# A change to a kernel

A Trainium2 kernel in raw Bass. Each change is traced through the code before it is run; then its result is given, and at the end why.

## The inputs

From the reference program:

~~~python
D_MODEL = 1024
BATCH = 1
SEQ = 256
DEPTH = 2
GROUP_WIDTH = D_MODEL // 4
N_GROUPS = 5
MIX_WIDTH = N_GROUPS * GROUP_WIDTH
POOL_WINDOWS = (2, 4, 8, 16)
POOL_CH = GROUP_WIDTH // len(POOL_WINDOWS)
CONV_WIDTH = 31
SHORT_CONV_WIDTH = 3
DIFF_HEADS = 4
DIFF_HEAD_DIM = GROUP_WIDTH // (2 * DIFF_HEADS)
MEM_HEADS = 4
MEM_HEAD_DIM = GROUP_WIDTH // MEM_HEADS
N_MEM = 256
Q_BLOCK = 128
PEER_HEADS = 8
PEER_N_KEYS = 128
PEER_N_EXPERTS = PEER_N_KEYS * PEER_N_KEYS
PEER_TOPK = 16
PEER_QUERY_DIM = 256
PEER_HALF = PEER_QUERY_DIM // 2
PEER_CHUNK = 128
EPS = 1e-6
IN_COLS = 10 * GROUP_WIDTH
IN_SPLITS = (GROUP_WIDTH, 3 * GROUP_WIDTH, 6 * GROUP_WIDTH, 9 * GROUP_WIDTH)
CHUNK = 64
N_MIXERS = 2
CONV_WIDTH_2 = 4
D_RNN = D_MODEL
LRU_BLOCKS = 8
LRU_BLOCK_W = D_RNN // LRU_BLOCKS
RG_C = 8.0
GDN_HEAD_DIM = 128
GDN_HEADS = max(4, D_MODEL // GDN_HEAD_DIM)
GDN_DK = GDN_HEAD_DIM
GDN_DV = GDN_HEAD_DIM
GDN_HK = GDN_HEADS * GDN_DK
GDN_HV = GDN_HEADS * GDN_DV
def setup_inputs(seed=0):
    out = dict(first_inputs(seed))
    for name, value in second_inputs(seed + 1).items():
        if name != "x":
            out[name + "_2"] = value
    return out
def setup_inputs(seed=0):
    import zlib
    import numpy as np
    out = dict(_drawn_inputs(seed))
    spreads = {}
    factors = {'conv_ln_g': 4.605,
     'conv_ln_b': 5.542,
     'diff_qk_norm': 3.674,
     'diff_subln': 5.76,
     'mem_norm': 3.932,
     'mem_qk_norm': 4.085,
     'norm_ffn': 7.346,
     'ada_b_2': 2.859,
     'norm_g_2': 7.913,
     'final_g_2': 8.646,
     'lru_conv_b_2': 8.0,
     'lru_gate_b_2': 24.492,
     'gdn_onorm_g_2': 32.459}
    for name, (base, spread) in spreads.items():
        noise = np.random.default_rng([zlib.crc32(name.encode()), seed]).standard_normal(out[name].shape)
        drawn = base * np.exp(spread * noise) if base else spread * noise
        out[name] = jnp.asarray(drawn.astype(out[name].dtype))
    for name, factor in factors.items():
        out[name] = (out[name] * factor).astype(out[name].dtype)
    return out
~~~

## The kernel

This version passes the check below. Parts that the changes do not touch are left out, as marked.

~~~python
import numpy as np
import concourse.bass as bass
from concourse import mybir
from contextlib import ExitStack
F32 = mybir.dt.float32
U32 = mybir.dt.uint32
F32R = mybir.dt.float32r
BF16 = mybir.dt.bfloat16
ALU = mybir.AluOpType
ACT = mybir.ActivationFunctionType
AX_X = mybir.AxisListType.X
P = 128
D = 1024
KD = D // P
T = 256
NT = T // P
LAYERS = 2
GW = 256
GT = GW // P
NGROUPS = 5
NIN = 20
NPROJ = 24
KMIX = NGROUPS * GT
TAPS = 31
SHORT = 3
DH = 32
MH = 64
HEADS = 4
PH = 8
NK = 128
TOPK = 16
SLOTS = PH * TOPK
HALF = TOPK // 2
NCAND = TOPK + (TOPK - 1) * HALF
EPS = 1e-6
WSLOTS = 4
WSIZE = KMIX * P
SPLITS = 3
XN_AT = NK * T - KD * T
NEG = -3.4028235e38
POOL_WINDOWS = (2, 4, 8, 16)
PADC = TAPS // 2
PADP = 8
HC = 128
C_NMIX, C_NMEM, C_NFFN, C_GROUP = 0, 8, 16, 24
C_CONV = 34
C_SCONV = C_CONV + GT * TAPS
C_LNG = C_SCONV + GT * SHORT
C_LNB = C_LNG + GT
C_QG = C_LNB + GT
C_PSCALE = C_QG + 4
C_SUBLN = C_PSCALE + GT
C_LINIT = C_SUBLN + 1
C_LAM = C_LINIT + 2
C_POOLW = C_LAM + 4 * DH
C_PW = C_POOLW + GT * P
NPAR = C_PW + GT * GW
K_ONES, K_IDENT, K_IOTA, K_BD32, K_BD64, K_EPS = 0, 128, 256, 384, 388, 390
K_EPS_DH, K_EPS_MH = 391, 392
NCONST = 394
K_COND = NCONST
NKEEP = K_COND + 2 * 24
X_INV, X_DIST = 0, GT * T
NXC = X_DIST + NT * T
HOTS = 3
G_BANKS = 2
ORDER = [2, 3, 4, 5, 0, 1, 12, 13, 14, 15, 16, 17, 6, 7, 8, 9, 10, 11, 18, 19]
N_A, N_GATE, N_POOL, N_SH, N_SB, N_SC, N_Q, N_K, N_V, N_MQ, N_MK, N_MV = 0, 2, 4, 6, 8, 10, 12, 14, 16, 18, 20, 22
POSITION_MAJOR = (N_V, N_V + 1, N_MV, N_MV + 1)
N_CONV_MEAN, N_POOL_OUT, N_CONV_VAR = 20, 21, 23
PARTED = [n for n in range(2, NIN) if n not in POSITION_MAJOR]
POOL_LOWS = 5
N_OUT = NPROJ
N_WQ = N_OUT + KD
N_ALL = N_WQ + 2 * PH
NCOND = 3 * KD
NPART = 16
ADA_PLACE = [0] * 4 + [n % 3 for n in range(NCOND - 4)]
ADA_EARLY = {8: 0, 18: 1, 20: 2, 22: 3}
ADA_LATE = {N_OUT + WSLOTS + 1: (18,), N_OUT + WSLOTS + 2: (19,), N_OUT + WSLOTS + 3: (20,),
            N_OUT + WSLOTS + 4: (21, 22), N_OUT + WSLOTS + 5: (23,)}
ADA_POOL = NCOND - 5
NE = 2 * NK
E_HOT = 2
assert (N_ALL + E_HOT) % WSLOTS == 2
class Link:
    def __init__(self, engine, sem):
        self.engine, self.sem, self.n = engine, sem, 0
    def __call__(self, instruction):
        instruction.then_inc(self.sem, 1)
        self.n += 1
        self.engine.wait_ge(self.sem, self.n)
class Sems:
    def __init__(self, nc, ctx, prefix):
        self.nc, self.ctx, self.prefix, self.by, self.nums = nc, ctx, prefix, {}, []
    def __call__(self, name):
        if name not in self.by:
            self.by[name] = self.ctx.enter_context(self.nc.semaphore(self.prefix + name))
            self.nums.append(self.by[name].num)
        return self.by[name]
    def range(self):
        low, high = min(self.nums), max(self.nums)
        assert high - low + 1 == len(self.nums)
        return range(low, high + 1)
class Region:
    def __init__(self, tensor, size):
        self.tensor, self.size, self.at = tensor, size, 0
    def __call__(self, *shape):
        n = int(np.prod(shape))
        view = self.tensor[:, self.at:self.at + n]
        self.at += n
        assert self.at <= self.size, (self.at, self.size)
        if len(shape) == 2:
            return view.rearrange("p (a b) -> p a b", a=shape[0])
        if len(shape) == 3:
            return view.rearrange("p (a b c) -> p a b c", a=shape[0], b=shape[1])
        if len(shape) == 4:
            return view.rearrange("p (a b c d) -> p a b c d", a=shape[0], b=shape[1], c=shape[2])
        return view
def first_block(nc, ctx, mem_, ins):
    nc_ps = mem_["ps"]
    xT, xr, big, wring, split, wr, const, work = (mem_[k] for k in ("xT", "xr", "big", "wring", "split", "wr", "const", "work"))
    d_w_in, d_w_kv, d_w_out, d_wq, d_sub, d_par, d_xc, d_mem, d_e, d_ada, d_c = ins
    xn = big[:, XN_AT:].rearrange("p (k t) -> p k t", k=KD)
# ... lines 125 to 127 left out
    iota = const[:, K_IOTA:K_IOTA + P]
# ... lines 129 to 163 left out
    r.at = C_NFFN + KD
    query = r(2 * PH, T)
    score = r(4, NT * 2, NK)
    spare = r(NT * 2, NK)
    topf = r(PH, NT, 2, TOPK)
    ex = r(NT * PH, TOPK)
    gsum = r(NT * PH)
    assert r.at <= KD * KD * P
    r.at = KD * KD * P
    sub = r(2 * PH, NK)
    cand = r(2, NT, NCAND)
    cand2 = r(NT, NCAND)
    top = r(PH, NT, 2, TOPK)
    topi = r(PH, NT, 2, TOPK).bitcast(U32)
    best = r(NT, PH, TOPK)
    besti = r(PH, NT, TOPK).bitcast(U32)
    row = r(PH, NT, TOPK).bitcast(U32)
    second_row = r(PH, NT, TOPK)
    column = r(PH, NT, TOPK)
    pickf = r(PH, NT, 2, TOPK)
    hit = r(2, TOPK, NT * 2 * TOPK)
    slot_t = r(NT, 3, SLOTS)
    w = Region(work, 4 * T)
    slot = w(3, T)
    w.at = 0
    act_e = w(2, T)
    wgt = w(2, T)
    hot = Region(mem_["wring_"], WSLOTS * WSIZE + P * 2)
    hot.at = WSIZE + D
    ha = hot(HOTS, 4, P)
    hb = hot(HOTS, 4, P)
    iota_ps = nc_ps[3][:, 0:P]
    GROUPS = T // 4
    out_e = big[:, 0:D]
    G = big[:, :].rearrange("p (t k) -> p t k", t=T)
    def lam_slopes(h):
        return 2.0 ** (-8.0 * (h + 1) / HEADS)
    def w_source(l, n):
        if n < NIN:
            return d_w_in[l, ORDER[n]]
        if n < N_OUT:
            return d_w_kv[l, n - NIN]
        if n < N_WQ:
            return d_w_out[l, n - N_OUT]
        return d_wq[l, n - N_WQ]
    cat_sq = proj[:, 0:KMIX]
    def part_low_wait(engine, j):
        if j < POOL_LOWS:
            engine.wait_ge(s("part_low_pool"), j + 1)
        else:
            engine.wait_ge(s("part_low_vector"), j - POOL_LOWS + 1)
    def modulation_tile(engine, ops, link, n):
        w_, at = ada[ADA_PLACE[n]], ADA_PLACE[n]
        engine.wait_ge(s(f"ada_loaded{at}"), 16 * ADA_PLACE[:n + 1].count(at))
        link(ops.tensor_tensor(w_, w_, cact, ALU.mult))
        width = D // 2
        while width > NPART:
            link(ops.tensor_tensor(w_[:, 0:width], w_[:, 0:width], w_[:, width:2 * width], ALU.add))
            width //= 2
        return ops.tensor_tensor(adap[:, n], w_[:, 0:NPART], w_[:, NPART:2 * NPART], ALU.add)
    def transposes(pe, u):
        pe.wait_ge(s("probs_ready"), u + 1)
        if u == 1:
            pe.wait_ge(s("root_early"), 1)
        if u >= 2:
            pe.wait_ge(s("pT_ready"), u - 1)
        for j in range(2 if u < 8 else 4):
            src = mix[:, u % 2, j * P:(j + 1) * P] if u < 8 else probs[:, u % 4, j // 2, (j % 2) * P:(j % 2 + 1) * P]
            last = nc.tensor.transpose(nc_ps[u % 2][:, j * P:(j + 1) * P], src, ident)
        last.then_inc(s("turned"), 1)
    def turn_evacuate(act, u):
        act.wait_ge(s("turned"), u + 1)
        if u < 8:
            h, qt = u // 2, u % 2
            nc.scalar.copy(pT[:, h, :, qt * P:(qt + 1) * P],
                           nc_ps[u % 2][:, 0:2 * P].rearrange("p (k q) -> p k q", k=NT)).then_inc(s("pT_ready"), 1)
        else:
            h = HEADS + u - 8
            nc.scalar.copy(pT[:, h].rearrange("p k (t q) -> p t k q", t=NT),
                           nc_ps[u % 2][:, 0:4 * P].rearrange("p (t k q) -> p t k q", t=NT, k=NT)).then_inc(s("pT_ready"), 1)
    with nc.Fori(0, LAYERS) as l:
        with nc.Block() as block:
            @block.sync
            def _(sp):
                def load_ada(n):
                    if ADA_PLACE[n] in ADA_PLACE[:n]:
                        last = max(i for i in range(n) if ADA_PLACE[i] == ADA_PLACE[n])
                        if last < ADA_POOL:
                            sp.wait_ge(s("ada_used_pool"), last + 1)
                        else:
                            sp.wait_ge(s("ada_used_vector"), last - ADA_POOL + 1)
                    sp.dma_start(ada[ADA_PLACE[n]], d_ada[l, n]).then_inc(s(f"ada_loaded{ADA_PLACE[n]}"), 16)
# ... lines 256 to 290 left out
            def _(pe):
                def w_tile(n):
                    pe.wait_ge(s(f"w_loaded{n % WSLOTS}"), 16 * (n // WSLOTS + 1))
                    return wring[:, n % WSLOTS]
                def sums(out, src, tiles, columns=ones[:, 0:1]):
                    for tt in range(NT):
                        for i in range(tiles):
                            last = nc.tensor.matmul(out[:, tt], src[:, i, tt * P:(tt + 1) * P], columns,
                                                    start=(i == 0), stop=(i == tiles - 1))
                    return last
                def spread(out, col):
                    for tt in range(NT):
                        last = nc.tensor.matmul(out[:, tt * P:(tt + 1) * P], col[:, tt].broadcast_to([P, P]), ident, start=True, stop=True)
                    return last
                def total(out, src, ready, first=0, tiles=KD, opened=True, closed=True):
                    for i in range(first, first + tiles):
                        if ready is not None:
                            pe.wait_ge(s(ready), i + 1)
                        last = nc.tensor.matmul(out, ones, src[:, i], start=(opened and i == first), stop=(closed and i == first + tiles - 1))
                    return last
# ... lines 311 to 431 left out
                pe.wait_ge(s("sq_diff"), 1)
                total(nc_ps[6][:, T:2 * T], cat_sq, None, GT * 2, GT).then_inc(s("sum_diff"), 1)
                order = [GT * g + i for g in (0, 3, 1, 4, 2) for i in range(GT)]
                for m in range(KD):
                    wt = w_tile(N_OUT + m)[:, 0:WSIZE].rearrange("p (k c) -> p k c", k=KMIX)
                    if m >= 4:
                        pe.wait_ge(s("out_added"), m - 3)
                    for i, k in enumerate(order):
                        if m == 0 and i % GT == 0:
                            pe.wait_ge(s("cat_ready"), i // (2 * GT) + 1)
                        last = nc.tensor.matmul(nc_ps[4 + m % 4][:, 0:T], wt[:, k], cat[:, k], start=(i == 0), stop=(i == KMIX - 1))
                    last.then_inc(s("w_used"), 1)
                    if m >= 1:
                        total(nc_ps[0][:, 0:T], sq, "sq_ffn", m - 1, 1, m == 1, False)
                total(nc_ps[0][:, 0:T], sq, "sq_ffn", KD - 1, 1, False, True).then_inc(s("sum_ffn"), 1)
                def key_scores(h):
                    pe.wait_ge(s("query_kept"), 2 * h + 2)
                    if h >= 4:
                        pe.wait_ge(s("score_kept"), h - 3)
                    for tt in range(NT):
                        for j in range(2):
                            last = nc.tensor.matmul(nc_ps[4 + h % 4][:, (2 * tt + j) * P:(2 * tt + j + 1) * P],
                                                    query[:, 2 * h + j, tt * P:(tt + 1) * P], sub[:, 2 * h + j], start=True, stop=True)
                    last.then_inc(s("score_ready"), 1)
                for m in range(2 * PH):
                    wt = w_tile(N_WQ + m)[:, 0:D].rearrange("p (k c) -> p k c", k=KD)
                    if m >= 4:
                        pe.wait_ge(s("query_kept"), m - 3)
                    for k in range(KD):
                        if m == 0:
                            pe.wait_ge(s("ffn_ready"), k + 1)
                        last = nc.tensor.matmul(nc_ps[m % 4][:, 0:T], wt[:, k], xn[:, k], start=(k == 0), stop=(k == KD - 1))
                    last.then_inc(s("w_used"), 1)
                    if m == 1:
                        pe.wait_ge(s("sub_loaded"), 32)
                        key_scores(0)
                    if m >= 4 and m % 2 == 0:
                        key_scores(m // 2 - 1)
                key_scores(PH - 1)
                pe.wait_ge(s("gates_ready"), 1)
                for tt in range(NT):
                    nc.tensor.transpose(nc_ps[2][:, tt * P:(tt + 1) * P], slot_t[:, tt, 2], ident)
                pe.wait_ge(s("slots_ready"), 1)
                pe.wait_ge(s("slots_pool"), PH - 1)
                for j in range(2):
                    for tt in range(NT):
                        last = nc.tensor.transpose(nc_ps[j][:, tt * P:(tt + 1) * P], slot_t[:, tt, j], ident)
# ... lines 479 to 495 left out
                def up(n, k, ready, wait_free):
                    pe.wait_ge(s("lo_done"), ready)
                    if wait_free is not None:
                        pe.wait_ge(s("act_used"), wait_free)
                    hi, lo = split[:, k % SPLITS, 0], split[:, k % SPLITS, 1]
                    for j in range(KD):
                        for a, x in ((hi, 0), (hi, 1), (lo, 0)):
                            last = nc.tensor.matmul(nc_ps[2 + n % 2][:, 0:T], a[:, j * P:(j + 1) * P], xr[:, x, j],
                                                    start=(j == 0 and a is hi and x == 0), stop=(j == KD - 1 and a is lo))
                    last.then_inc(s("split_used"), 1)
                def down(n, k, ready, wgt_, stop=False):
                    pe.wait_ge(s("lo_done"), ready)
                    pe.wait_ge(s("wgt_ready"), wgt_)
                    hi, lo = split[:, k % SPLITS, 0], split[:, k % SPLITS, 1]
                    for tt in range(NT):
                        for x, v in ((0, hi), (0, lo), (1, hi)):
                            for c in range(2):
                                last = nc.tensor.matmul(nc_ps[4 + 2 * tt + c][:, 0:512], wr[:, x, n % 2, tt * P:(tt + 1) * P],
                                                        v[:, c * 512:(c + 1) * 512], start=False, stop=stop and x == 1, skip_group_check=True)
                    last.then_inc(s("split_used"), 1)
# ... lines 516 to 535 left out
            def _(act):
                def root(src, dst, n, width, ready, done):
                    act.wait_ge(s(ready), 1)
                    nc.scalar.activation(dst, src, ACT.Sqrt, scale=1.0 / width, bias=eps).then_inc(s(done), 1)
                def squares(src, done, ready=None):
                    for k in range(KD):
                        if ready is not None:
                            act.wait_ge(s(ready), k + 1)
                        nc.scalar.activation(sq[:, k], src[:, k], ACT.Square).then_inc(s(done), 1)
                def part_high(j):
                    n = PARTED[j]
                    act.wait_ge(s(f"w_loaded{n % WSLOTS}"), 16 * (n // WSLOTS + 1))
                    if j >= SPLITS:
                        act.wait_ge(s("w_used"), PARTED[j - SPLITS] + 1)
                    nc.scalar.copy(split[:, j % SPLITS, 0], wring[:, n % WSLOTS, 0:D]).then_inc(s("part_high"), 1)
                squares(xT, "sq_x")
                root(nc_ps[4][:, 0:T], rms[:, 0], T, D, "sum_x", "root_x")
# ... lines 553 to 557 left out
                for n in range(NPROJ):
# ... lines 559 to 579 left out
                    act.wait_ge(s("w_used"), n + 1)
                    nc.scalar.copy(proj[:, n], nc_ps[n % 4][:, 0:T]).then_inc(s("proj_kept"), 1)
                    if n == N_MK + 1:
                        act.wait_ge(s("proj_kept"), N_MK + 2)
# ... lines 584 to 617 left out
                act.wait_ge(s("conv_out"), 1)
                nc.scalar.copy(cat[:, GT:2 * GT], nc_ps[0][:, 0:GT * T].rearrange("p (a t) -> p a t", a=GT)).then_inc(s("conv_kept"), 1)
                act.wait_ge(s("attn_out"), 1)
                nc.scalar.copy(cat[:, 2 * GT:3 * GT], nc_ps[2][:, 0:GT * T].rearrange("p (a t) -> p a t", a=GT))
                nc.scalar.activation(sq[:, 0:GT], nc_ps[2][:, 0:GT * T].rearrange("p (a t) -> p a t", a=GT), ACT.Square).then_inc(s("sq_sub"), 1)
                act.wait_ge(s("attn_out"), 2)
                nc.scalar.copy(cat[:, 4 * GT:5 * GT], nc_ps[3][:, 0:GT * T].rearrange("p (a t) -> p a t", a=GT)).then_inc(s("mem_kept"), 1)
                act.wait_ge(s("conv_kept"), 1)
                nc.scalar.activation(cat_sq[:, GT:2 * GT], cat[:, GT:2 * GT], ACT.Square)
                act.wait_ge(s("mem_kept"), 1)
                nc.scalar.activation(cat_sq[:, 4 * GT:5 * GT], cat[:, 4 * GT:5 * GT], ACT.Square).then_inc(s("sq_late"), 1)
                act.wait_ge(s("sum_sub"), 1)
                nc.scalar.activation(small[:, 8:16], nc_ps[6][:, 0:8], ACT.Sqrt, scale=1.0 / MH, bias=eps).then_inc(s("root_sub"), 1)
                act.wait_ge(s("sum_late"), 1)
                for i, g in enumerate((1, 4)):
                    last = nc.scalar.activation(rms_g[g], nc_ps[1][:, i * T:(i + 1) * T], ACT.Sqrt, scale=1.0 / GW, bias=eps)
                last.then_inc(s("root_late"), 1)
                act.wait_ge(s("diff_scaled"), 1)
                nc.scalar.activation(cat_sq[:, 2 * GT:3 * GT], cat[:, 2 * GT:3 * GT], ACT.Square).then_inc(s("sq_diff"), 1)
                root(nc_ps[6][:, T:2 * T], rms_g[2], T, GW, "sum_diff", "root_diff")
                squares(xT, "sq_ffn", "out_added")
                root(nc_ps[0][:, 0:T], rms[:, 0], T, D, "sum_ffn", "root_ffn")
                act.wait_ge(s("ffn_ready"), KD)
                act.wait_ge(s("ada_summed"), 1)
                nc.scalar.copy(cond[:, bass.ds(l, 1)].squeeze(1), adap[:, :, 0])
                def score_keep(h):
                    act.wait_ge(s("score_ready"), h + 1)
                    if h >= 4:
                        act.wait_ge(s("score_used"), h - 3)
                    nc.scalar.copy(score[:, h % 4], nc_ps[4 + h % 4][:, :].rearrange("p (a c) -> p a c", a=2 * NT)).then_inc(s("score_kept"), 1)
                def index_float(h):
                    act.wait_ge(s("halves_placed"), h + 1)
                    nc.scalar.copy(topf[:, h], topi[:, h]).then_inc(s("top_float"), 1)
                def distances(h, first):
                    act.wait_ge(s("picked"), h + 1)
                    if h >= 2:
                        act.wait_ge(s("slots_pool"), h - 1)
                    for a in range(first, first + TOPK // 2):
                        last = nc.scalar.activation(hit[:, h % 2, a], pickf[:, h].rearrange("p t j a -> p (t j a)"), ACT.Abs, scale=-1.0, bias=iota[:, a:a + 1])
                    last.then_inc(s("distanced"), 1)
                def one_hots(h):
                    act.wait_ge(s("distanced"), 2 * h + 2)
                    nc.scalar.activation(hit[:, h % 2], hit[:, h % 2], ACT.Relu, scale=-1.0, bias=1.0).then_inc(s("placed"), 1)
                for m in range(2 * PH):
                    act.wait_ge(s("w_used"), N_WQ + m + 1)
                    nc.scalar.copy(query[:, m], nc_ps[m % 4][:, 0:T]).then_inc(s("query_kept"), 1)
                    if m == 1:
                        score_keep(0)
                    if m >= 4 and m % 2 == 0:
                        score_keep(m // 2 - 1)
                        index_float(m // 2 - 2)
                    if m >= 7:
                        h = (m - 7) // 2
                        distances(h, 0 if m % 2 == 1 else TOPK // 2)
                        if m % 2 == 0:
                            one_hots(h)
                act.wait_ge(s("query_kept"), 2 * PH)
                nc.scalar.copy(iota_ps, iota).then_inc(s("iota_there"), 1)
                score_keep(PH - 1)
                index_float(PH - 2)
                for h in (4, 5):
                    if h == 5:
                        distances(h, 0)
                    distances(h, TOPK // 2)
                    one_hots(h)
                act.wait_ge(s("best_shifted"), 1)
                nc.scalar.activation(ex, ex, ACT.Exp).then_inc(s("best_exp"), 1)
                index_float(PH - 1)
                for j in range(2):
                    act.wait_ge(s("slots_turned"), j + 1)
                    if j == 0:
                        nc.scalar.copy(slot[:, 2], nc_ps[2][:, 0:T])
                    last = nc.scalar.copy(slot[:, j], nc_ps[j][:, 0:T])
                last.then_inc(s("slots_kept"), 1)
                for g in range(GROUPS):
                    act.wait_ge(s("g_ready"), g + 1)
                    nc.scalar.copy(G[:, 4 * g:4 * g + 4], nc_ps[g % G_BANKS][:, :].rearrange("p (a c) -> p a c", a=4)).then_inc(s("g_kept"), 1)
                def high(k, slot_, loaded, free):
                    act.wait_ge(s(f"w_loaded{slot_}"), loaded)
                    if free is not None:
                        act.wait_ge(s("split_used"), free)
                    nc.scalar.copy(split[:, k % SPLITS, 0], wring[:, slot_, 0:D]).then_inc(s("hi_done"), 1)
                def gelu(n, used):
                    act.wait_ge(s("split_used"), used)
                    nc.scalar.activation(act_e[:, n % 2], nc_ps[2 + n % 2][:, 0:T], ACT.Gelu).then_inc(s("act_used"), 1)
# ... lines 703 to 722 left out
            def _(pool):
# ... lines 724 to 735 left out
                W_ = T + 2 * PADP
# ... lines 737 to 758 left out
                def candidates(h):
                    pool.wait_ge(s("halves_done"), h + 1)
                    if h >= 2:
                        pool.wait_ge(s("cand_used"), h - 1)
                    nc.gpsimd.tensor_tensor(cand[:, h % 2, :, 0:TOPK], top[:, h, :, 0, 0:1].broadcast_to([P, NT, TOPK]), top[:, h, :, 1], ALU.add)
                    nc.gpsimd.tensor_tensor(cand[:, h % 2, :, TOPK:].rearrange("p t (a b) -> p t a b", b=HALF),
                                            top[:, h, :, 0, 1:].unsqueeze(3).broadcast_to([P, NT, TOPK - 1, HALF]),
                                            top[:, h, :, 1, 0:HALF].unsqueeze(2).broadcast_to([P, NT, TOPK - 1, HALF]), ALU.add).then_inc(s("cand_ready"), 1)
                def keyed(h):
                    if h < PH - 2:
# ... lines 769 to 791 left out
            def _(dve):
                link = Link(dve, s("dve_link"))
                def recip(v, ready, done):
                    dve.wait_ge(s(ready), 1)
                    nc.vector.reciprocal(v, v).then_inc(s(done), 1)
                def normed(dst, src, gain, rms_, ready, done):
                    dve.wait_ge(s(ready), 1)
                    for k in range(KD):
                        nc.vector.scalar_tensor_tensor(dst[:, k], src[:, k], gain[:, k:k + 1], rms_, ALU.mult, ALU.mult).then_inc(s(done), 1)
                def grouped(groups, done):
                    for g in groups:
                        for k in (GT * g, GT * g + 1):
                            last = nc.vector.scalar_tensor_tensor(cat[:, k], cat[:, k], par[:, C_GROUP + k:C_GROUP + k + 1], rms_g[g],
                                                                  ALU.mult, ALU.mult)
                    last.then_inc(s(done), 1)
# ... lines 807 to 810 left out
                link(nc.vector.tensor_copy(xr[:, 0], xn))
                nc.vector.tensor_tensor(xr[:, 1], xn, xr[:, 0].bitcast(F32), ALU.subtract).then_inc(s("x_parts"), 1)
                recip(rms[:, 1], "root_mem", "rstd_mem")
                normed(memn, memT, par[:, C_NMEM:C_NMEM + KD], rms[:, 1], "rstd_mem", "memn_ready")
# ... lines 815 to 826 left out
                for k in range(TAPS):
                    for i in range(GT):
# ... lines 829 to 835 left out
                        if k == 0:
                            nc.vector.tensor_scalar(conv[:, 0, i], src, tap, None, ALU.mult).then_inc(s("conv_tap"), 1)
                        else:
                            dve.wait_ge(s("conv_tap"), GT * (k - 1) + i + 1)
# ... lines 840 to 882 left out
                def maxima(u):
                    dve.wait_ge(s("scores_ready"), u + 1)
                    if u >= 4:
                        dve.wait_ge(s("exp_ready"), u - 3)
                    nc.vector.tensor_reduce(small[:, 112 + 2 * (u % 4):114 + 2 * (u % 4)], nc_ps[4 + u % 4][:, :].rearrange("p (j k) -> p j k", j=2),
                                            AX_X, ALU.max, negate=True).then_inc(s("max_ready"), 1)
                def combine(u):
                    dve.wait_ge(s("exp_ready"), u + 1)
# ... lines 891 to 942 left out
                for h in range(PH + 1):
# ... lines 944 to 947 left out
                    if h >= 1:
                        dve.wait_ge(s("cand_ready"), h)
                        rows += [(best[:, tt, h - 1], besti[:, h - 1, tt], cand[:, (h - 1) % 2, tt], cand2[:, tt]) for tt in range(NT)]
                    for v, at_, x, y in rows:
                        last = nc.vector.max(v[:, 0:8], x)
                    link(last)
                    for v, at_, x, y in rows:
                        nc.vector.max_index(at_[:, 0:8], v[:, 0:8], x)
                        last = nc.vector.match_replace(y, v[:, 0:8], x, NEG)
                    link(last)
                    if h < PH:
                        dve.sem_inc(s("score_used"), 1)
                    if h >= 1:
                        dve.sem_inc(s("cand_used"), 1)
                    for v, at_, x, y in rows:
                        last = nc.vector.max(v[:, 8:16], y)
                    link(last)
                    if h < PH:
                        dve.sem_inc(s("halves_done"), 1)
                    for n, (v, at_, x, y) in enumerate(rows):
                        last = nc.vector.max_index(at_[:, 8:16], v[:, 8:16], y)
                        if h < PH and n == 2 * NT - 1:
                            last.then_inc(s("halves_placed"), 1)
                    if h >= 1:
                        link(last)
                        if h == PH:
                            bt = best.rearrange("p t h a -> p (t h) a")
                            nc.vector.tensor_tensor(ex, bt, bt[:, :, 0:1].broadcast_to([P, NT * PH, TOPK]), ALU.subtract).then_inc(s("best_shifted"), 1)
                        at_ = besti[:, h - 1]
                        link(nc.vector.tensor_scalar(row[:, h - 1], at_, 3, None, ALU.logical_shift_right))
                        nc.vector.tensor_scalar(pickf[:, h - 1, :, 0], row[:, h - 1], -1.0, 0.0, ALU.add, ALU.max)
                        nc.vector.tensor_scalar(second_row[:, h - 1], row[:, h - 1], 1.0, float(HALF), ALU.is_equal, ALU.mult)
                        link(nc.vector.scalar_tensor_tensor(column[:, h - 1], row[:, h - 1], -float(HALF), at_, ALU.mult, ALU.add))
                        nc.vector.tensor_tensor(pickf[:, h - 1, :, 1], second_row[:, h - 1], column[:, h - 1], ALU.add).then_inc(s("picked"), 1)
                        if h >= PH - 1:
                            dve.wait_ge(s("picked"), h)
                            dve.wait_ge(s("iota_there"), 1)
                            if h >= 3:
                                dve.wait_ge(s("slots_pool"), h - 2)
                            nc.vector.tensor_tensor(hit[:, (h - 1) % 2], iota_ps[:, 0:TOPK].unsqueeze(2).broadcast_to([P, TOPK, NT * 2 * TOPK]),
                                                    pickf[:, h - 1].rearrange("p t j a -> p (t j a)").unsqueeze(1).broadcast_to([P, TOPK, NT * 2 * TOPK]),
                                                    ALU.is_equal).then_inc(s("placed_vector"), 1)
                h = PH - 1
                x = hit[:, h % 2]
                dve.wait_ge(s("best_exp"), 1)
                link(nc.vector.reduce_sum(gsum, ex, AX_X))
                link(nc.vector.reciprocal(gsum, gsum))
                nc.vector.tensor_tensor(slot_t[:, :, 2].rearrange("p t (h a) -> p t h a", h=PH), ex.rearrange("p (t h) a -> p t h a", t=NT),
                                        gsum.rearrange("p (t h) -> p t h", t=NT).unsqueeze(3).broadcast_to([P, NT, PH, TOPK]), ALU.mult).then_inc(s("gates_ready"), 1)
# ... lines 997 to 1005 left out
                dve.wait_ge(s("w_used"), N_ALL)
                dve.wait_ge(s("iota_there"), 1)
                def first_hot(g):
                    if g >= HOTS:
                        dve.wait_ge(s("g_ready"), g - HOTS + 1)
                    nc.vector.tensor_tensor(ha[:, g % HOTS], iota_ps.unsqueeze(1).broadcast_to([P, 4, P]), slot[:, 0, 4 * g:4 * g + 4].unsqueeze(2).broadcast_to([P, 4, P]),
                                            ALU.is_equal).then_inc(s("first_hot"), 1)
                first_hot(0)
                for g in range(GROUPS):
# ... lines 1015 to 1018 left out
                    nc.vector.tensor_tensor(hb[:, g % HOTS], iota_ps.unsqueeze(1).broadcast_to([P, 4, P]), slot[:, 1, 4 * g:4 * g + 4].unsqueeze(2).broadcast_to([P, 4, P]),
                                            ALU.is_equal).then_inc(s("second_hot"), 1)
                dve.wait_ge(s("g_kept"), GROUPS)
                def gated(n, tile, ready, links):
                    dve.wait_ge(s("act_used"), ready)
                    nc.vector.tensor_tensor(wgt[:, n % 2], act_e[:, n % 2], G[:, :, bass.ds(tile, 1)].squeeze(2), ALU.mult).then_inc(s("w_full"), 1)
                    dve.wait_ge(s("w_full"), links)
                    nc.vector.tensor_copy(wr[:, 0, n % 2], wgt[:, n % 2]).then_inc(s("w_high"), 1)
                    dve.wait_ge(s("w_high"), links)
                    nc.vector.tensor_tensor(wr[:, 1, n % 2], wgt[:, n % 2], wr[:, 0, n % 2].bitcast(F32), ALU.subtract).then_inc(s("wgt_ready"), 1)
                def low(k, ready):
                    dve.wait_ge(s("hi_done"), ready)
                    nc.vector.tensor_tensor(split[:, k % SPLITS, 1], wring[:, (N_ALL + k) % WSLOTS, 0:D],
                                            split[:, k % SPLITS, 0].bitcast(F32), ALU.subtract).then_inc(s("lo_done"), 1)
# ... lines 1033 to 1050 left out
LH = 8
CTAPS = 4
RG_C = 8.0
R2 = 5
NPAIR = LH * NT
GRP = 4
LEVELS = (1, 2, 4, 8, 16, 32, 64)
KBANKS = ((4, 5, 6), (7, 0, 1))
Q_NORM = 0
Q_FINAL = Q_NORM + 2 * KD
Q_ADAB = Q_FINAL + KD
Q_LCW = Q_ADAB + 2 * 3 * KD
Q_LCB = Q_LCW + LH * CTAPS
Q_LGB = Q_LCB + LH
Q_LAM = Q_LGB + 2 * LH
Q_GCW = Q_LAM + LH
Q_ONORM = Q_GCW + 3 * LH * CTAPS
Q_ALOG = Q_ONORM + 1
Q_DT = Q_ALOG + LH
NPAR2 = Q_DT + LH
M_TRI, M_LEVEL = 0, P
NMASK = P + len(LEVELS) * P
# ... lines 1073 to 1088 left out
def lru_layer(nc, ctx, m, d_in, d_gate, d_out, d_par):
# ... lines 1090 to 1094 left out
    xn = b(KD, T)
# ... lines 1096 to 1109 left out
    N_G, N_O = NIN2, NIN2 + 2
    N_END = N_O + KD
    cd = cond[:, 0]
    with nc.Block() as block:
        @block.sync
        def _(sy):
            sy.dma_start(par, d_par).then_inc(s("par_loaded"), 16)
            for n in range(N_END):
                if n >= R2:
                    sy.wait_ge(s("lo_done" if n - R2 < NIN2 else "used"), n - R2 + 1)
                src = d_in[n] if n < N_G else d_gate[n - N_G] if n < N_O else d_out[n - N_O]
                sy.dma_start(ring[n % R2], src).then_inc(s(f"loaded{n % R2}"), 16)
        @block.tensor
        def _(pe):
            def tile_of(n):
                pe.wait_ge(s(f"loaded{n % R2}"), 16 * (n // R2 + 1))
                return ring[n % R2].rearrange("p (k c) -> p k c", k=KD)
            def gates(n):
                pe.wait_ge(s("convolved"), n + 1)
                for g in range(2):
                    i = 2 * n + g
                    wt = tile_of(N_G + g)
                    if i >= 4:
                        pe.wait_ge(s("gates_kept"), i - 3)
                    nc.tensor.matmul(ps[4 + i % 4][:, 0:T], wt[:, n], xc[:, n], start=True, stop=True).then_inc(s("gates"), 1)
            norm_pe(nc, pe, s, ps[4][:, 0:T], sq, ones)
            for n in range(NIN2):
# ... lines 1137 to 1155 left out
        def _(act):
# ... lines 1157 to 1163 left out
            def gates_keep(n):
                for g in range(2):
                    i = 2 * n + g
                    act.wait_ge(s("gates"), i + 1)
                    nc.scalar.activation((rt, it)[g][:, n], ps[4 + i % 4][:, 0:T], ACT.Sigmoid,
                                         bias=par[:, Q_LGB + g * LH + n:Q_LGB + g * LH + n + 1]).then_inc(s("gates_kept"), 1)
            for n in range(NIN2):
                act.wait_ge(s("used"), n + 1)
                out = xpad[:, n, CTAPS - 1:] if n < LH else zs[:, n - LH]
                nc.scalar.copy(out, ps[n % 4][:, 0:T]).then_inc(s("kept"), 1)
                if n + SPLITS < NIN2:
                    chunk_high(nc, act, s, split, ring, n + SPLITS)
# ... lines 1176 to 1191 left out
        def _(pool):
            nc.gpsimd.memset(xpad[:, :, 0:CTAPS - 1], 0.0).then_inc(s("pads"), 1)
            for n in range(NIN2):
                chunk_low(nc, pool, s, split, ring, n)
            for i in range(2):
                v = slice(i * (LH // 2), (i + 1) * (LH // 2))
                pool.wait_ge(s("gates_kept"), (i + 1) * LH)
                nc.gpsimd.tensor_tensor(it[:, v], it[:, v], xc[:, v], ALU.mult).then_inc(s("ix_ready"), 1)
        @block.vector
        def _(dve):
# ... lines 1202 to 1213 left out
            HL = LH // 2
# ... lines 1215 to 1234 left out
def flat(v):
    return v.rearrange("p a b -> p (a b)")
# ... lines 1237 to 1253 left out
def chunk_high(nc, act, s, split, ring, n):
    act.wait_ge(s(f"loaded{n % R2}"), 16 * (n // R2 + 1))
    if n >= SPLITS:
        act.wait_ge(s("used"), n - SPLITS + 1)
    nc.scalar.copy(split[:, n % SPLITS, 0], ring[n % R2]).then_inc(s("hi_done"), 1)
def chunk_low(nc, pool, s, split, ring, n):
    pool.wait_ge(s("hi_done"), n + 1)
    nc.gpsimd.tensor_tensor(split[:, n % SPLITS, 1], ring[n % R2], split[:, n % SPLITS, 0].bitcast(F32), ALU.subtract).then_inc(s("lo_done"), 1)
def chunk_product(nc, pe, s, out, split, xr, n):
    pe.wait_ge(s("lo_done"), n + 1)
    for k in range(KD):
        if n == 0:
            pe.wait_ge(s("x_parts"), k + 1)
        for a, x in ((0, 0), (0, 1), (1, 0)):
            last = nc.tensor.matmul(out, split[:, n % SPLITS, a, k * P:(k + 1) * P], xr[:, x, k],
                                    start=(k == 0 and a == 0 and x == 0), stop=(k == KD - 1 and a == 1))
    return last
def x_parts(nc, dve, s, xr, xn):
    for k in range(KD):
        dve.wait_ge(s("xn_ready"), k + 1)
        nc.vector.tensor_copy(xr[:, 0, k], xn[:, k]).then_inc(s("x_high"), 1)
    for k in range(KD):
        dve.wait_ge(s("x_high"), k + 1)
        nc.vector.tensor_tensor(xr[:, 1, k], xn[:, k], xr[:, 0, k].bitcast(F32), ALU.subtract).then_inc(s("x_parts"), 1)
def norm_pe(nc, pe, s, out, sq, ones):
    for k in range(KD):
        pe.wait_ge(s("sq_x"), k + 1)
        last = nc.tensor.matmul(out, ones, sq[:, k], start=(k == 0), stop=(k == KD - 1))
    last.then_inc(s("sum_x"), 1)
def norm_act(nc, act, s, total, sq, xT, rms, eps):
    for k in range(KD):
        nc.scalar.activation(sq[:, k], xT[:, k], ACT.Square).then_inc(s("sq_x"), 1)
    act.wait_ge(s("sum_x"), 1)
    nc.scalar.activation(rms, total, ACT.Sqrt, scale=1.0 / D, bias=eps).then_inc(s("root_x"), 1)
def modulate_act(nc, act, s, xn, cd):
    act.wait_ge(s("cond_ready"), 1)
    for k in range(KD):
        act.wait_ge(s("scaled"), k + 1)
        nc.scalar.activation(xn[:, k], xn[:, k], ACT.Identity, bias=cd[:, k:k + 1]).then_inc(s("xn_ready"), 1)
def norm_dve(nc, dve, link, s, rms, xT, dst, gain, g, cd):
    link(nc.vector.scalar_tensor_tensor(gain, cd[:, KD:2 * KD], 1.0, g, ALU.add, ALU.mult))
    dve.wait_ge(s("root_x"), 1)
    link(nc.vector.reciprocal(rms, rms))
    for k in range(KD):
        nc.vector.scalar_tensor_tensor(dst[:, k], xT[:, k], gain[:, k:k + 1], rms, ALU.mult, ALU.mult).then_inc(s("scaled"), 1)
def gdn_layer(nc, ctx, m, d_in, d_ab, d_out, d_mask, out):
# ... lines 1300 to 1320 left out
    xn = attn.rearrange("p h t c -> p h (t c)")
    Tm = b(LH, NT, P)
    Um = b(LH, NT, P)
    X = sq.rearrange("p (a h) t -> p a h t", a=2)[:, 0].rearrange("p h (t c) -> p h t c", t=NT)
    BT = sq.rearrange("p (a h) t -> p a h t", a=2)[:, 1].rearrange("p h (t c) -> p h t c", t=NT)
# ... lines 1326 to 1332 left out
    def cols(i):
        return small[:, 16 * i:16 * (i + 1)].rearrange("p (t h) -> p t h", t=NT)
# ... lines 1335 to 1342 left out
    NQ = 4 * LH
    N_END = NQ + KD
    NG = NPAIR // GRP
    def grp(v, q):
        return v[:, 2 * q:2 * q + 2].rearrange("p h t c -> p (h t) c")
    with nc.Block() as block:
        @block.sync
        def _(sy):
# ... lines 1351 to 1358 left out
            for k in range(KD):
                sy.wait_ge(s("scaled"), KD + k + 1)
                sy.dma_start(out[:, k], xn[:, k]).then_inc(s("stored"), 16)
            sy.wait_ge(s("stored"), 16 * KD)
        @block.tensor
        def _(pe):
            def tile_of(n):
                pe.wait_ge(s(f"loaded{n % R2}"), 16 * (n // R2 + 1))
                return ring[n % R2].rearrange("p (k c) -> p k c", k=KD)
            def final_sum(k):
                pe.wait_ge(s("sq_f"), k + 1)
                return nc.tensor.matmul(ps[0][:, 0:T], ones, sq[:, k], start=(k == 0), stop=(k == KD - 1))
# ... lines 1371 to 1518 left out
        def _(act):
# ... lines 1520 to 1530 left out
            for n in range(NQ):
                act.wait_ge(s("used"), n + 1)
                if n < 3 * LH:
                    nc.scalar.copy(pad[:, n, CTAPS - 1:], ps[n % 4][:, 0:T]).then_inc(s("kept"), 1)
                else:
                    nc.scalar.activation(zs[:, n - 3 * LH], ps[n % 4][:, 0:T], ACT.Silu).then_inc(s("kept"), 1)
# ... lines 1537 to 1571 left out
            for v in range(1, len(LEVELS)):
                for q in range(NG):
                    act.wait_ge(s("x_done"), v * NG + q + 1)
                    nc.scalar.copy(grp(X, q), ps[q][:, :].rearrange("p (a c) -> p a c", a=GRP)).then_inc(s("x_kept"), 1)
            for q in range(NG):
                act.wait_ge(s("u_done"), q + 1)
                nc.scalar.copy(grp(u_, q), ps[q][:, :].rearrange("p (a c) -> p a c", a=GRP)).then_inc(s("u_kept"), 1)
                if q >= 2:
                    hh = q - 2
                    act.wait_ge(s("wT_done"), hh + 1)
                    nc.scalar.copy(wT[:, 4 * hh:4 * hh + 4], ps[4 + hh][:, :].rearrange("p (a c) -> p a c", a=4)).then_inc(s("wT_kept"), 1)
            for hh in range(2):
                act.wait_ge(s("state_done"), hh + 1)
                nc.scalar.copy(state[:, 4 * hh:4 * hh + 4], ps[6 + hh][:, :].rearrange("p (a c) -> p a c", a=4)).then_inc(s("state_kept"), 1)
            for q in range(NG):
                act.wait_ge(s("o_done"), q + 1)
# ... lines 1588 to 1723 left out
def build(nc, a, out):
    ctx = ExitStack()
    with ctx:
        def sb(name, size, dt=F32):
            return ctx.enter_context(nc.sbuf_tensor(name, [P, size], dt))
# ... lines 1729 to 1740 left out
        m["ps"] = [ctx.enter_context(nc.psum_tensor(f"bank{i}", [P, 512], F32)) for i in range(8)]
        loaded = ctx.enter_context(nc.semaphore("start_loaded"))
        with nc.Block() as block:
            @block.sync
            def _(sp):
                sp.dma_start(m["xT"], a["x"]).then_inc(loaded, 16)
                sp.dma_start(m["const"][:, 0:NCONST], a["const"]).then_inc(loaded, 16)
                sp.wait_ge(loaded, 32)
# ... lines 1749 to 1754 left out
def columns(w):
    *lead, k, n = w.shape
    v = w.reshape(*lead, k // P, P, n // P, P)
    v = np.moveaxis(v, -2, -4)
    v = np.swapaxes(v, -3, -2)
    return np.ascontiguousarray(v).reshape(*lead, n // P, P, k // P * P)
def per_channel(v):
    return np.swapaxes(v.reshape(v.shape[0], -1, P), 1, 2)
# ... lines 1763 to 1779 left out
def layout(i):
    L = LAYERS
# ... lines 1782 to 1808 left out
    for j in range(2):
        p[:, :, C_QG + j] = np.tile(f["diff_qk_norm"][:, j], (1, P // DH))
        p[:, :, C_QG + 2 + j] = np.tile(f["mem_qk_norm"][:, j], (1, P // MH))
    p[:, :, C_PSCALE:C_PSCALE + GT] = per_channel(f["pool_scale"])
    p[:, :, C_SUBLN] = np.tile(f["diff_subln"], (1, P // MH))
# ... lines 1814 to 1824 left out
    a["c"] = np.tile(f["c_2"].reshape(1, D), (P, 1))
# ... lines 1826 to 1855 left out
def kernel(**inputs):
    import concourse.bacc as bacc
    from concourse.bass_utils import run_bass_kernel_spmd
    arrays = layout(inputs)
    nc = bacc.Bacc("TRN2", target_bir_lowering=False, num_devices=1)
    dram = {k: nc.dram_tensor(f"in_{k}", v.shape, mybir.dt.from_np(v.dtype), kind="ExternalInput").ap() for k, v in arrays.items()}
    out = nc.dram_tensor("out", (P, KD, T), F32, kind="ExternalOutput").ap()
    build(nc, dram, out)
    r = run_bass_kernel_spmd(nc, [{f"in_{k}": v for k, v in arrays.items()}], core_ids=[0])
    y = np.asarray(r.results[0]["out"])
    return np.ascontiguousarray(y.transpose(2, 1, 0)).reshape(1, T, D)
~~~

## The check

Each version is built for the chip and then run in the instruction-level simulator with its race detector on. The run must end, and the outputs must be finite and agree with the reference within bounds. A version can fail by a data race, a semaphore race, a deadlock, NaN or inf, wrong values, a read of memory that it has not written, or a refusal by the build. The simulator fills memory that was never written with NaN and refuses most reads of bytes that still belong to an earlier tile. The race detector takes semaphore waits and drains, with what follows from them, as order. Queue order serves between TensorE's matmuls and transposes, except in the row-tile case below; on another engine it does not order a compute instruction's write after an earlier compute instruction's read, whatever the distance. It also counts as data races, when nothing orders them, two engines on one PSUM bank and 32-partition quadrant, reads included; two matmuls from different row tiles of one tiling mode into one bank and quadrant; and two Pool instructions in which different Q7 cores both read or both write the same 16 partitions, the cores being counted from each operand's start partition. A wait on an engine's compute instruction covers its earlier compute instructions. Most reads of SBUF or PSUM bytes last written under another tensor's name are refused, padding included.

## Change 1, to the kernel above

~~~diff
--- before.py
+++ after.py
@@ -63,6 +63,7 @@
 X_INV, X_DIST = 0, GT * T
 NXC = X_DIST + NT * T
 HOTS = 3
+QBANKS = 3
 G_BANKS = 2
 ORDER = [2, 3, 4, 5, 0, 1, 12, 13, 14, 15, 16, 17, 6, 7, 8, 9, 10, 11, 18, 19]
 N_A, N_GATE, N_POOL, N_SH, N_SB, N_SC, N_Q, N_K, N_V, N_MQ, N_MK, N_MV = 0, 2, 4, 6, 8, 10, 12, 14, 16, 18, 20, 22
@@ -177,8 +178,6 @@
     topi = r(PH, NT, 2, TOPK).bitcast(U32)
     best = r(NT, PH, TOPK)
     besti = r(PH, NT, TOPK).bitcast(U32)
-    row = r(PH, NT, TOPK).bitcast(U32)
-    second_row = r(PH, NT, TOPK)
     column = r(PH, NT, TOPK)
     pickf = r(PH, NT, 2, TOPK)
     hit = r(2, TOPK, NT * 2 * TOPK)
@@ -192,7 +191,9 @@
     hot.at = WSIZE + D
     ha = hot(HOTS, 4, P)
     hb = hot(HOTS, 4, P)
-    iota_ps = nc_ps[3][:, 0:P]
+    iota_ps = nc_ps[QBANKS][:, 0:P]
+    row = nc_ps[QBANKS][:, P:P + 2 * NT * TOPK].bitcast(U32).rearrange("p (h t a) -> p h t a", h=2, t=NT)
+    second_row = nc_ps[QBANKS][:, 2 * P:2 * P + 2 * NT * TOPK].rearrange("p (h t a) -> p h t a", h=2, t=NT)
     GROUPS = T // 4
     out_e = big[:, 0:D]
     G = big[:, :].rearrange("p (t k) -> p t k", t=T)
@@ -455,12 +456,12 @@
                     last.then_inc(s("score_ready"), 1)
                 for m in range(2 * PH):
                     wt = w_tile(N_WQ + m)[:, 0:D].rearrange("p (k c) -> p k c", k=KD)
-                    if m >= 4:
-                        pe.wait_ge(s("query_kept"), m - 3)
+                    if m >= QBANKS:
+                        pe.wait_ge(s("query_kept"), m - QBANKS + 1)
                     for k in range(KD):
                         if m == 0:
                             pe.wait_ge(s("ffn_ready"), k + 1)
-                        last = nc.tensor.matmul(nc_ps[m % 4][:, 0:T], wt[:, k], xn[:, k], start=(k == 0), stop=(k == KD - 1))
+                        last = nc.tensor.matmul(nc_ps[m % QBANKS][:, 0:T], wt[:, k], xn[:, k], start=(k == 0), stop=(k == KD - 1))
                     last.then_inc(s("w_used"), 1)
                     if m == 1:
                         pe.wait_ge(s("sub_loaded"), 32)
@@ -640,6 +641,7 @@
                 act.wait_ge(s("ffn_ready"), KD)
                 act.wait_ge(s("ada_summed"), 1)
                 nc.scalar.copy(cond[:, bass.ds(l, 1)].squeeze(1), adap[:, :, 0])
+                nc.scalar.copy(iota_ps, iota).then_inc(s("iota_there"), 1)
                 def score_keep(h):
                     act.wait_ge(s("score_ready"), h + 1)
                     if h >= 4:
@@ -660,7 +662,7 @@
                     nc.scalar.activation(hit[:, h % 2], hit[:, h % 2], ACT.Relu, scale=-1.0, bias=1.0).then_inc(s("placed"), 1)
                 for m in range(2 * PH):
                     act.wait_ge(s("w_used"), N_WQ + m + 1)
-                    nc.scalar.copy(query[:, m], nc_ps[m % 4][:, 0:T]).then_inc(s("query_kept"), 1)
+                    nc.scalar.copy(query[:, m], nc_ps[m % QBANKS][:, 0:T]).then_inc(s("query_kept"), 1)
                     if m == 1:
                         score_keep(0)
                     if m >= 4 and m % 2 == 0:
@@ -671,8 +673,6 @@
                         distances(h, 0 if m % 2 == 1 else TOPK // 2)
                         if m % 2 == 0:
                             one_hots(h)
-                act.wait_ge(s("query_kept"), 2 * PH)
-                nc.scalar.copy(iota_ps, iota).then_inc(s("iota_there"), 1)
                 score_keep(PH - 1)
                 index_float(PH - 2)
                 for h in (4, 5):
@@ -970,15 +970,17 @@
                             last.then_inc(s("halves_placed"), 1)
                     if h >= 1:
                         link(last)
+                        if h == 1:
+                            dve.wait_ge(s("iota_there"), 1)
                         if h == PH:
                             bt = best.rearrange("p t h a -> p (t h) a")
                             nc.vector.tensor_tensor(ex, bt, bt[:, :, 0:1].broadcast_to([P, NT * PH, TOPK]), ALU.subtract).then_inc(s("best_shifted"), 1)
                         at_ = besti[:, h - 1]
-                        link(nc.vector.tensor_scalar(row[:, h - 1], at_, 3, None, ALU.logical_shift_right))
-                        nc.vector.tensor_scalar(pickf[:, h - 1, :, 0], row[:, h - 1], -1.0, 0.0, ALU.add, ALU.max)
-                        nc.vector.tensor_scalar(second_row[:, h - 1], row[:, h - 1], 1.0, float(HALF), ALU.is_equal, ALU.mult)
-                        link(nc.vector.scalar_tensor_tensor(column[:, h - 1], row[:, h - 1], -float(HALF), at_, ALU.mult, ALU.add))
-                        nc.vector.tensor_tensor(pickf[:, h - 1, :, 1], second_row[:, h - 1], column[:, h - 1], ALU.add).then_inc(s("picked"), 1)
+                        link(nc.vector.tensor_scalar(row[:, h % 2], at_, 3, None, ALU.logical_shift_right))
+                        nc.vector.tensor_scalar(pickf[:, h - 1, :, 0], row[:, h % 2], -1.0, 0.0, ALU.add, ALU.max)
+                        nc.vector.tensor_scalar(second_row[:, h % 2], row[:, h % 2], 1.0, float(HALF), ALU.is_equal, ALU.mult)
+                        link(nc.vector.scalar_tensor_tensor(column[:, h - 1], row[:, h % 2], -float(HALF), at_, ALU.mult, ALU.add))
+                        nc.vector.tensor_tensor(pickf[:, h - 1, :, 1], second_row[:, h % 2], column[:, h - 1], ALU.add).then_inc(s("picked"), 1)
                         if h >= PH - 1:
                             dve.wait_ge(s("picked"), h)
                             dve.wait_ge(s("iota_there"), 1)
~~~

### Trace

1. The hunks, in order.
 - A new constant `QBANKS = 3`.
 - `row` and `second_row` leave region `r`, so `column`, `pickf`, `hit` and `slot_t` move down by 2 * 256 = 512 elements.
 - `iota_ps` is `nc_ps[QBANKS][:, 0:P]`, still bank 3. `row` becomes columns 128:192 and `second_row` columns 256:320 of bank 3, each with two copies.
 - The query product on PE rotates over banks 0, 1, 2 and waits `query_kept` >= m - 2 from m = 3.
 - The ACT copy of iota moves before the query loop.
 - The ACT query copy reads `nc_ps[m % 3]`.
 - The late iota copy and its `query_kept` 16 wait go.
 - DVE waits `iota_there` at h = 1 and indexes `row` and `second_row` by h % 2.

2. Shapes. `2 * NT * TOPK` = 64. With h=2 and t=2 the rearrangement leaves a=16, and `row[:, h % 2]` is [P, 2, 16], the same shape as the old `row[:, h - 1]`. The bitcast from F32 to U32 keeps 4-byte elements. Byte ranges in the 2048-byte bank are iota 0:512, row 512:768 and second_row 1024:1280, all disjoint.

3. Is every new operand legal? Only DVE lines touch `row` and `second_row` in the printed text. The shift reads `at_` in SBUF and writes U32 to PSUM, a 4-byte write. The two tensor_scalar instructions have one PSUM input. `scalar_tensor_tensor(column, row, ..., at_)` has `row` in PSUM and `at_` in SBUF. The last add takes `second_row` from PSUM and `column` from SBUF. The Trainium skill's PSUM page allows at most one PSUM tensor input to a VectorE instruction, and each of these has at most one. Pool cannot reach PSUM; `keyed` is partly left out, and its printed lines name neither view.

4. Query banks. At m = 0, 1, 2 the banks are 0, 1, 2 with no query wait. Bank 0 was read by the ACT root of `sum_ffn`; product 0 waits `ffn_ready`, which follows that root. Banks 1 and 2 last had ACT readers (`root_late`, `sq_sub`) earlier in ACT's queue than that root, and its completion covers them. At m = 3 the bank is 0 with wait 1, so copy 0 is finished. At m = 9 the bank is 0 with wait 7, and the bank's last reader is copy 6, the seventh increment. At m = 15 the bank is 0 with wait 13, and copy 12 is the thirteenth. The count fits every trip.

5. Does the shallower rotation close a cycle? Product m needs copy m - 3. ACT at m = 7 issues copy 7 and then waits `picked` 1, which comes from DVE trip 1. That trip needs candidates of h = 0 and the scores of h = 1. `key_scores(1)` is issued by PE after product 4 and kept by ACT at m = 4, already past.
 At m = 8 ACT waits `score_ready` 4, from `key_scores(3)` after product 8. Product 8 needs `query_kept` 6 and the scores need `query_kept` 8, both given by copies 0 to 7.
 At m = 15 ACT waits `w_used` for product 15, whose own wait asks for 13 copies, and `key_scores(6)` ahead of it on PE asks for 14; copies 0 to 14 are already issued. `distances(4, 0)` then waits `picked` 5, from DVE trip 5. Its scores for h = 5 were kept at m = 12. No wait points forward.

6. The new DVE wait at h = 1 needs the iota copy. ACT issues that copy after `ffn_ready` 8 and `ada_summed` 1, both waits already present and before any query copy. DVE signals normalised rows before this section. The line that increments `ada_summed` is left out, but ACT already had to pass it before copy 0, and DVE trip 0 depended on those copies. The new wait adds nothing unsatisfiable.

7. What else can be in bank 3 when ACT copies iota early? The memory attention result is there; its ACT reader increments `mem_kept`, and ACT itself waits that before the square. PE's writes to bank 3 precede `attn_out` 2, and later PE work, up to `sum_ffn`, uses banks 0, 1, 4 to 7 in the printed lines. `ffn_ready` follows `sum_ffn`, which covers earlier PE instructions. Earlier ACT projection copies from bank 3 lie before completed ACT increments. Any earlier DVE access is covered where DVE signals `ffn_ready`. The copy meets an idle bank.

8. Bank 3 during the search. PE now writes queries to 0, 1, 2 and scores to 4 to 7. The gate transpose goes to bank 2 and the slot transposes to 0 and 1. ACT reads banks 0 to 2 and 4 to 7. Its `distances` bias uses `iota` from SBUF, not `iota_ps`. After the copy only DVE touches bank 3, and its first touch is the shift at h = 1, behind `dve.wait_ge(s("iota_there"), 1)`. DVE trip 0 has no such access.

9. Reuse of the two copies. Trip 1 uses index 1, trip 2 index 0, trip 3 index 1, trip 8 index 0. Could trip 3's write of `row[1]` race trip 1's reads? The `column` instruction of trip 1 is linked and covers all three readers. `second_row[1]` is read by trip 1's last add, after that link. Trip 2 has several links before trip 3, starting with `link(last)` after max, and their waits cover earlier DVE instructions, so the add is complete. Within a trip, row's write is linked before its readers, and `second_row`'s write precedes the linked `column`. The same holds at trip 8.

10. Removed wait `query_kept` 16 on ACT. What did it guard? Bank 3's query 15 before the iota copy, a hazard that no longer exists. Did it also order others? `score_keep(7)` waits `score_ready` 8 and `score_used` 4. `distances(4, 8)` writes the other half of the trip 4 hit buffer, and `one_hots` waits `distanced` 10. `distances(5)` waits `slots_pool` 4, behind `placed`. None leaned on it.
 PE's transposes reuse banks 2, 0 and 1. Query 14 is in bank 2, 15 in bank 0, 13 in bank 1, and `key_scores(7)` waits `query_kept` 16 on PE before them. This reader of bank 0 is new and is covered.

11. Shifted buffers. Before, `column` began at 13104; now it begins at 12592. `pickf` is 12848:13360, `hit` 13360:15408, `slot_t` 15408:16176. They stay disjoint, their sizes are unchanged, and the space used in region `r` shrinks. `hit` is first written by ACT after `ffn_ready` and `ada_summed`; `slot_t` is written only after one-hots or gates; `pickf` and `column` occupy space DVE wrote in the same trip before. The earlier tenants of the region are in left-out lines, but the area lies inside the one used before.

12. After the search PE's `up` writes bank 3 columns 0:256, overlapping `row`. DVE's one-hot reads of `iota_ps` in the same bank come later than its `row` accesses, so any order that protected those reads protects `row` too. The product for odd n waits `lo_done`, and printed `low` uses follow the one-hot loop's `g_kept` wait. `iota_ps` is not overwritten by `row`, and the final comparisons still read iota intact.

13. Weighing. No fault was found. The riskiest new access is DVE's `row` write into bank 3 at h = 1, beside ACT's iota copy and PE's query products. It is closed by the `iota_there` wait at h = 1 together with `nc_ps[m % QBANKS]`, which keeps PE and ACT off bank 3. The values are unchanged. The forecast is a pass, with a small residue for left-out lines.

Verdict before the run: it passes the check (chance of passing: 90 in 100).

### Result

The version passed the check. It also gave the right result on a Trainium2 chip.

## Why change 1 passed

A near version failed with a data race:

~~~text
PsumBankConflict: PSUM bank conflict (core 0): DVE WRITE(bank1) and the earlier PE WRITE(bank1) both use PSUM bank 1, partitions 0-31, and nothing orders them: the earlier instruction is PE instruction #788 and engine DVE is only synchronized with PE instructions through #780.
Prior Instruction I-1581 :  PE Matmult out=[dt.float32@bank1_set:[[512, 128], [1, 256]]] in=[dt.float32@big_set+32512:[[32768, 128], [1, 256]], dt.float32@weight_ring_set+2176:[[5376, 128], [1, 128]]] start_tensor_calc=False stop_tensor_calc=True tile_size=(128, 128) tile_position=(0, 0)  update:S[m_w_used]++1
[cut]
~~~

From that version to this one:

~~~diff
--- before.py
+++ after.py
@@ -64,4 +64,5 @@
 NXC = X_DIST + NT * T
 HOTS = 3
+QBANKS = 3
 G_BANKS = 2
 ORDER = [2, 3, 4, 5, 0, 1, 12, 13, 14, 15, 16, 17, 6, 7, 8, 9, 10, 11, 18, 19]
@@ -191,7 +192,7 @@
     ha = hot(HOTS, 4, P)
     hb = hot(HOTS, 4, P)
-    iota_ps = nc_ps[3][:, T:T + P]
-    row = nc_ps[1][:, T:T + PH * NT * TOPK].rearrange("p (h t a) -> p h t a", h=PH, t=NT)
-    second_row = nc_ps[2][:, T:T + PH * NT * TOPK].rearrange("p (h t a) -> p h t a", h=PH, t=NT)
+    iota_ps = nc_ps[QBANKS][:, 0:P]
+    row = nc_ps[QBANKS][:, P:P + 2 * NT * TOPK].bitcast(U32).rearrange("p (h t a) -> p h t a", h=2, t=NT)
+    second_row = nc_ps[QBANKS][:, 2 * P:2 * P + 2 * NT * TOPK].rearrange("p (h t a) -> p h t a", h=2, t=NT)
     GROUPS = T // 4
     out_e = big[:, 0:D]
@@ -456,10 +457,10 @@
                 for m in range(2 * PH):
                     wt = w_tile(N_WQ + m)[:, 0:D].rearrange("p (k c) -> p k c", k=KD)
-                    if m >= 4:
-                        pe.wait_ge(s("query_kept"), m - 3)
+                    if m >= QBANKS:
+                        pe.wait_ge(s("query_kept"), m - QBANKS + 1)
                     for k in range(KD):
                         if m == 0:
                             pe.wait_ge(s("ffn_ready"), k + 1)
-                        last = nc.tensor.matmul(nc_ps[m % 4][:, 0:T], wt[:, k], xn[:, k], start=(k == 0), stop=(k == KD - 1))
+                        last = nc.tensor.matmul(nc_ps[m % QBANKS][:, 0:T], wt[:, k], xn[:, k], start=(k == 0), stop=(k == KD - 1))
                     last.then_inc(s("w_used"), 1)
                     if m == 1:
@@ -641,4 +642,5 @@
                 act.wait_ge(s("ada_summed"), 1)
                 nc.scalar.copy(cond[:, bass.ds(l, 1)].squeeze(1), adap[:, :, 0])
+                nc.scalar.copy(iota_ps, iota).then_inc(s("iota_there"), 1)
                 def score_keep(h):
                     act.wait_ge(s("score_ready"), h + 1)
@@ -661,5 +663,5 @@
                 for m in range(2 * PH):
                     act.wait_ge(s("w_used"), N_WQ + m + 1)
-                    nc.scalar.copy(query[:, m], nc_ps[m % 4][:, 0:T]).then_inc(s("query_kept"), 1)
+                    nc.scalar.copy(query[:, m], nc_ps[m % QBANKS][:, 0:T]).then_inc(s("query_kept"), 1)
                     if m == 1:
                         score_keep(0)
@@ -672,6 +674,4 @@
                         if m % 2 == 0:
                             one_hots(h)
-                act.wait_ge(s("query_kept"), 2 * PH)
-                nc.scalar.copy(iota_ps, iota).then_inc(s("iota_there"), 1)
                 score_keep(PH - 1)
                 index_float(PH - 2)
@@ -971,13 +971,15 @@
                     if h >= 1:
                         link(last)
+                        if h == 1:
+                            dve.wait_ge(s("iota_there"), 1)
                         if h == PH:
                             bt = best.rearrange("p t h a -> p (t h) a")
                             nc.vector.tensor_tensor(ex, bt, bt[:, :, 0:1].broadcast_to([P, NT * PH, TOPK]), ALU.subtract).then_inc(s("best_shifted"), 1)
                         at_ = besti[:, h - 1]
-                        link(nc.vector.tensor_scalar(row[:, h - 1].bitcast(U32), at_, 3, None, ALU.logical_shift_right))
-                        nc.vector.tensor_scalar(pickf[:, h - 1, :, 0], row[:, h - 1].bitcast(U32), -1.0, 0.0, ALU.add, ALU.max)
-                        nc.vector.tensor_scalar(second_row[:, h - 1], row[:, h - 1].bitcast(U32), 1.0, float(HALF), ALU.is_equal, ALU.mult)
-                        link(nc.vector.scalar_tensor_tensor(column[:, h - 1], row[:, h - 1].bitcast(U32), -float(HALF), at_, ALU.mult, ALU.add))
-                        nc.vector.tensor_tensor(pickf[:, h - 1, :, 1], second_row[:, h - 1], column[:, h - 1], ALU.add).then_inc(s("picked"), 1)
+                        link(nc.vector.tensor_scalar(row[:, h % 2], at_, 3, None, ALU.logical_shift_right))
+                        nc.vector.tensor_scalar(pickf[:, h - 1, :, 0], row[:, h % 2], -1.0, 0.0, ALU.add, ALU.max)
+                        nc.vector.tensor_scalar(second_row[:, h % 2], row[:, h % 2], 1.0, float(HALF), ALU.is_equal, ALU.mult)
+                        link(nc.vector.scalar_tensor_tensor(column[:, h - 1], row[:, h % 2], -float(HALF), at_, ALU.mult, ALU.add))
+                        nc.vector.tensor_tensor(pickf[:, h - 1, :, 1], second_row[:, h % 2], column[:, h - 1], ALU.add).then_inc(s("picked"), 1)
                         if h >= PH - 1:
                             dve.wait_ge(s("picked"), h)
~~~

The easiest place to break is `row[:, h % 2]`. VectorE now writes PSUM while TensorE still streams query products and ScalarE evacuates them. The deciding rule is the PSUM page's bank rule: two engines on one bank and quadrant need an order between them, even at disjoint columns.

The line that holds it is `nc_ps[m % QBANKS]` with `QBANKS = 3`. It keeps products and their copies in banks 0 to 2, while scores use 4 to 7, so `iota_ps`, `row` and `second_row` share bank 3 with neither. ScalarE's one write there precedes the loop, and `dve.wait_ge(s("iota_there"), 1)` at h = 1 orders it before VectorE's first write. `query_kept` >= m - 2 keeps the shorter rotation safe.

The near version placed `row` in `nc_ps[1]` and `second_row` in `nc_ps[2]`, with products over `nc_ps[m % 4]`. Its message names a DVE write and a PE write in bank 1. The PE instruction is 256 columns wide, reads the last tile of `xn` (32512 = `XN_AT` + 7 * 256) against ring slot 1 and increments `m_w_used`. It ends eight matmuls after #780, which fits query product 5 right after `key_scores(1)`. The DVE write is likely the shift into `row`. The columns from `T` on were disjoint, but the bank was shared with no wait.

The two copies of `row` are ordered by the links around `column`.

The trace in hindsight. The forecast was right. Step 8 decided it: during the search only DVE touches bank 3 once the iota copy is done. Steps 4, 5, 9 and 10 support it with the rotation counts, the absence of a cycle, the h % 2 reuse and the removed wait. Step 12 speaks of printed uses of `low`, but only its definition is printed, after the `g_kept` wait; the calls are in left-out lines and can only follow it. Steps 6 and 7 rested on left-out lines for who increments `ada_summed` and `ffn_ready`. Step 11 did so for earlier tenants of the region, and step 12 for the order before `up` reuses bank 3. The simulator pass settles those doubts for the checker, and the correct chip run agrees.

To carry over. When vector scratch moves into PSUM beside a running matmul rotation, list every engine's banks over the whole overlap, not the columns. If the rotation shrinks to free a bank, recount its reuse waits and find the wait before the scratch's first write.
